# A change to a kernel

A Trainium2 kernel in Tile for eight cores. Each change is traced through the code before it is run; then its result is given, and at the end why.

## The inputs

From the reference program:

~~~python
D_MODEL = 1024
BATCH = 1
SEQ = 512
DEPTH = 2
GRID_W = 64
CTX_LEN = 256
N_MIXERS = 2
N_MLA_LAYERS = (DEPTH + N_MIXERS - 1) // N_MIXERS
N_POOL_LAYERS = DEPTH // N_MIXERS
MLA_HEADS = 8
QK_NOPE_DIM = 128
QK_ROPE_DIM = 64
V_HEAD_DIM = 128
Q_LORA_RANK = 384
KV_LORA_RANK = 256
MLA_IN_DIM = Q_LORA_RANK + KV_LORA_RANK + QK_ROPE_DIM
ROPE_THETA = 10000.0
Q_BLOCK = 128
POOL_WINDOWS = (2, 4, 8, 16)
N_POOL_GROUPS = 4
POOL_GROUP_DIM = D_MODEL // N_POOL_GROUPS
PEER_HEADS = 8
PEER_N_KEYS = 128
PEER_N_EXPERTS = PEER_N_KEYS * PEER_N_KEYS
PEER_QUERY_DIM = 256
PEER_HALF = PEER_QUERY_DIM // 2
PEER_TOPK = 16
PEER_BLOCK = 128
LN_EPS = 1e-5
RMS_EPS = 1e-6
DEEPNORM_ALPHA = (2.0 * DEPTH) ** 0.25
DEEPNORM_BETA = (8.0 * DEPTH) ** -0.25
N_MOD = 6
kernel_name = "hybrid_mla_pool_peer_prefix_dit"
~~~

The reference program's inputs, by name, type and shape, before any split over the cores:

~~~text
x: bfloat16 [1, 512, 1024]
c: bfloat16 [1, 1024]
ctx: bfloat16 [1, 256, 1024]
c_ctx: bfloat16 [1024]
w_mod: bfloat16 [2, 1024, 6144]
b_mod: bfloat16 [2, 6144]
ln_g: bfloat16 [2, 2, 1024]
ln_b: bfloat16 [2, 2, 1024]
mla_w_in: bfloat16 [1, 1024, 704]
mla_q_norm: bfloat16 [1, 384]
mla_kv_norm: bfloat16 [1, 256]
mla_w_uq: bfloat16 [1, 384, 1536]
mla_w_ukv: bfloat16 [1, 256, 2048]
mla_w_o: bfloat16 [1, 1024, 1024]
pool_w_in: bfloat16 [1, 1024, 1024]
pool_w_grp: bfloat16 [1, 4, 256, 256]
pool_scale: bfloat16 [1, 1024]
pool_w_out: bfloat16 [1, 1024, 1024]
peer_w_q: bfloat16 [2, 1024, 2048]
peer_k1: bfloat16 [2, 8, 128, 128]
peer_k2: bfloat16 [2, 8, 128, 128]
peer_u: bfloat16 [2, 16384, 1024]
peer_v: bfloat16 [2, 16384, 1024]
~~~

## The kernel

This version passes the check below.

~~~python
import numpy as np
from concourse import bass, mybir
from concourse.masks import make_identity
AF = mybir.ActivationFunctionType
OP = mybir.AluOpType
AX = mybir.AxisListType
BF = mybir.dt.bfloat16
F32 = mybir.dt.float32
I32 = mybir.dt.int32
GRP = [list(range(8))]
KB = 1024
ALPHA = (2.0 * 2) ** 0.25
CORES = ("core_a", "core_b", "hbm")
def input_shard_spec():
    return {
        "x": (None, CORES, None),
        "ctx": (None, CORES, None),
        "mla_w_uq": (None, None, CORES),
        "mla_w_ukv": (None, None, CORES),
        "peer_u": (None, CORES, None),
        "peer_v": (None, CORES, None),
    }
def _rope_tables():
    rows_n = 512 // 64
    row = np.repeat(np.arange(rows_n), 64).astype(np.float32)
    col = np.tile(np.arange(64), rows_n).astype(np.float32)
    freqs = (10000.0 ** (-np.arange(16, dtype=np.float32) / 16)).astype(np.float32)
    ang = np.concatenate([row[:, None] * freqs, col[:, None] * freqs], axis=-1).astype(np.float32)
    return np.cos(ang).astype(np.float32), np.sin(ang).astype(np.float32)
def _tables():
    cos, sin = _rope_tables()
    kt = np.zeros((8, 128, 96), np.float32)
    kt[:, 0:64, 64:] = 2.0
    for r in range(8):
        c, s = 2 * cos[64 * r:64 * r + 64].T, 2 * sin[64 * r:64 * r + 64].T
        kt[r, :, :64] = np.concatenate([c, c, s, s], axis=0)
    qt = np.concatenate([cos.T, cos.T, sin.T, sin.T], axis=0).astype(np.float32)
    full = np.zeros((4, 512, 512), np.float32)
    for g, w in enumerate((2, 4, 8, 16)):
        for t in range(512):
            lo, hi = max(t - w // 2, 0), min(t + w // 2, 512)
            full[g, lo:hi, t] += 1.0 / (hi - lo)
            full[g, t, t] -= 1.0
    own = np.zeros((8, 128, 256), np.float32)
    hA0 = np.zeros((8, 128, 256), np.float32)
    hA1 = np.zeros((8, 128, 256), np.float32)
    hB = np.zeros((8, 64, 256), np.float32)
    hC = np.zeros((8, 64, 256), np.float32)
    for r in range(8):
        for g in range(4):
            blk = full[g][:, 64 * r:64 * r + 64]
            o = blk[64 * r:64 * r + 64]
            own[r, 0:64, g * 64:g * 64 + 64] = o
            own[r, 64:128, g * 64:g * 64 + 64] = o
            for q in range(8):
                if q == r:
                    continue
                first = blk[64 * q:64 * q + 8]
                last = blk[64 * q + 56:64 * q + 64]
                hA0[r, q * 16:q * 16 + 8, g * 64:g * 64 + 64] = last
                hA1[r, q * 16 + 8:q * 16 + 16, g * 64:g * 64 + 64] = first
                hB[r, q * 8:q * 8 + 8, g * 64:g * 64 + 64] = first
                hC[r, q * 8:q * 8 + 8, g * 64:g * 64 + 64] = last
    x0 = np.concatenate([own[:, 0:64], hB], axis=1)
    x1 = np.concatenate([hC, own[:, 64:128]], axis=1)
    pb = np.concatenate([x0, x1, hA0, hA1], axis=2)
    pair = np.zeros((128, 128), np.float32)
    for p in range(128):
        for q in range(128):
            if p % 64 == q % 64:
                pair[p, q] = 0.5
    iota7 = np.broadcast_to(np.arange(128, dtype=np.int32)[None], (128, 128)).copy()
    return kt, qt, pb, pair, iota7
def kernel(tc, ins, outs):
    nc = tc.nc
    V, S, P, T = nc.vector, nc.scalar, nc.gpsimd, nc.tensor
    kt_np, qt_np, pb_np, pair_np, iota7_np = _tables()
    ktab = nc.inline_tensor(kt_np, name="ktab")
    qtab = nc.inline_tensor(qt_np, name="qtab")
    pbtab = nc.inline_tensor(pb_np, name="pbtab")
    pairtab = nc.inline_tensor(pair_np, name="pairtab")
    iotatab = nc.inline_tensor(iota7_np, name="iotatab")
    eyetab = nc.inline_tensor(np.eye(128, dtype=np.float32), name="eyetab")
    pid = nc.gpsimd.partition_id()
    from contextlib import ExitStack
    st = ExitStack()
    R = st.enter_context(tc.sbuf_pool(name="R", bufs=1))
    SP_ = st.enter_context(tc.sbuf_pool(name="small", bufs=1))
    PS = st.enter_context(tc.psum_pool(name="ps", bufs=4))
    ET = mybir.EngineType
    st.enter_context(tc.manual_schedule(engines={ET.PE, ET.Activation, ET.DVE, ET.SP, ET.Pool}))
    SYNC = mybir.DependencyInfo(mybir.DependencyClass.Sync, mybir.DependencyReason.DATA)
    def rt(shape, dt, off, name):
        return R.tile(shape, dt, offset=off, name=name)
    def sm(shape, dt, name, **kw):
        return SP_.tile(shape, dt, name=name, **kw)
    def psA(shape=(128, 512), dt=F32, name="psa"):
        return PS.tile(list(shape), dt, tag="a", name=name)
    def psT(shape=(128, 512), dt=F32, name="pst"):
        return PS.tile(list(shape), dt, tag="t", name=name)
    dma = nc.sync.dma_start
    chain = []
    def bulk(out, in_, after=None, depth=3):
        i = dma(out=out, in_=in_)
        if len(chain) >= depth:
            tc.add_manual_dep(i.ins, chain[-depth].ins.name, SYNC)
        if after is not None:
            tc.add_manual_dep(i.ins, after.ins.name, SYNC)
        chain.append(i)
        return i
    def bcast(out, src, **kw):
        with tc.collective(replica_groups=GRP, shared_outs=[out], sems=1) as cc:
            inc = cc.remote_dma_broadcast_einops(out, src, remote_sem=cc.sems[0], **kw)
            cc.wait_inc(cc.sems[0], inc, acquire=[out])
    oA, oB, oC, oD, oF, oG, oH, oI, oJ, oK = [k * KB for k in (0, 32, 64, 96, 112, 128, 144, 160, 168, 172)]
    def newton(y, b, nh, steps, wide):
        for _ in range(steps):
            if wide:
                V.tensor_mul(b, y, y)
                V.tensor_mul(b, b, nh)
            else:
                V.scalar_tensor_tensor(out=b, in0=y, scalar=nh, in1=y, op0=OP.mult, op1=OP.mult)
            V.scalar_tensor_tensor(out=y, in0=b, scalar=1.5, in1=y, op0=OP.add, op1=OP.mult)
    def rsqrt(out, x, sign, eps, w, steps):
        a = SP_.tile([128, w], F32, tag=f"rsa{w}", name="rsa")
        b = SP_.tile([128, w], F32, tag=f"rsb{w}", name="rsb")
        nh = SP_.tile([128, w], F32, tag=f"rsc{w}", name="rsc")
        V.tensor_scalar(out=a[:], in0=x, scalar1=sign, scalar2=eps, op0=OP.mult, op1=OP.add)
        V.tensor_scalar(out=nh[:], in0=x, scalar1=-0.5 * sign, scalar2=-0.5 * eps, op0=OP.mult, op1=OP.add)
        V.tensor_scalar(out=b[:].bitcast(I32), in0=a[:].bitcast(I32), scalar1=1, scalar2=None, op0=OP.logical_shift_right)
        V.tensor_scalar(out=out.bitcast(I32), in0=b[:].bitcast(I32), scalar1=-1.0, scalar2=float(0x5F3759DF), op0=OP.mult, op1=OP.add)
        newton(out, b[:], nh[:], steps, w > 1)
    def warm_pe(n, ps_of=psT):
        ps = ps_of([128, 256], F32, "warmp")
        for _ in range(n):
            T.matmul(ps[:], lhsT=idb[:], rhs=idf[:].bitcast(BF), start=True, stop=True)
    idb = sm([128, 128], BF, "idb")
    idf = sm([128, 128], F32, "idf")
    pairm = sm([128, 128], F32, "pairm")
    iob = sm([128, 128], BF, "iob")
    onesf = sm([128, 128], F32, "onesf")
    V.memset(onesf[:], 1.0)
    onesb = sm([128, 128], BF, "onesb")
    V.memset(onesb[:], 1.0)
    rows = sm([77, 128], BF, "rows")
    rowsb = rt([96, 128], BF, oJ + 2 * KB, "rowsb")
    cc_t = sm([128, 2, 8], BF, "cc_t")
    warm = sm([128, 1], F32, "warm")
    V.memset(warm[:], 0.0)
    nc.scalar.dma_start(out=cc_t[:, 0, :], in_=ins["c"].rearrange("o (p k) -> p (o k)", k=8))
    nc.scalar.dma_start(out=cc_t[:, 1, :], in_=ins["c_ctx"].rearrange("(p k) -> p k", k=8))
    nc.scalar.dma_start(out=idf[:], in_=eyetab[:, :])
    S.activation(warm[:], warm[:], AF.Exp)
    pid_s = nc.sync.partition_id()
    wsrc = ins["w_mod"].rearrange("i (p k) n -> i p k n", k=8)
    wm0a = rt([128, 8, 256], BF, oK, "wm0a")
    for k in range(0, 8, 4):
        dma(out=wm0a[:, k:k + 4, :], in_=wsrc[0][:, k:k + 4, bass.ds(pid_s * 256, 256)])
    x96 = rt([96, 1024], BF, oI, "x96")
    dma(out=x96[0:64, :], in_=ins["x"][0])
    dma(out=x96[64:96, :], in_=ins["ctx"][0])
    dma(out=rowsb[:], in_=ins["b_mod"].rearrange("i (k p) -> (i k) p", p=128))
    w_in = rt([128, 8, 704], BF, oG, "w_in")
    wisrc = ins["mla_w_in"][0].rearrange("(k p) n -> p k n", p=128)
    for k in range(0, 8, 2):
        bulk(w_in[:, k:k + 2, :], wisrc[:, k:k + 2, :], depth=2)
    dma(out=rows[0:32, :], in_=ins["ln_g"].rearrange("i j (k p) -> (i j k) p", p=128))
    dma(out=rows[32:64, :], in_=ins["ln_b"].rearrange("i j (k p) -> (i j k) p", p=128))
    dma(out=rows[64:67, :], in_=ins["mla_q_norm"].rearrange("o (k p) -> (o k) p", p=128))
    dma(out=rows[67:69, :], in_=ins["mla_kv_norm"].rearrange("o (k p) -> (o k) p", p=128))
    dma(out=rows[69:77, :], in_=ins["pool_scale"].rearrange("o (k p) -> (o k) p", p=128))
    xb = rt([128, 512], BF, oJ, "xb")
    dma(out=xb[0:64, :], in_=ins["x"][0][:, 0:512])
    dma(out=xb[64:128, :], in_=ins["x"][0][:, 512:1024])
    dma(out=pairm[:], in_=pairtab[:, :])
    wm0b = rt([128, 8, 512], BF, oF, "wm0b")
    for k in range(0, 8, 2):
        bulk(wm0b[:, k:k + 2, :], wsrc[0][:, k:k + 2, bass.ds(2048 + pid_s * 512, 512)], depth=2)
    ktb = rt([128, 96], F32, oG + 14976, "ktb")
    P.dma_start(out=ktb[:], in_=ktab[bass.ds(pid, 1), :, :].rearrange("o p f -> (o p) f"))
    uqr = rt([128, 3, 192], BF, oG + 11264, "uqr")
    ukv = rt([128, 2, 256], BF, oG + 12416, "ukv")
    qtb = rt([128, 512], F32, oB + 30720, "qtb")
    iota7 = sm([128, 128], I32, "iota7")
    P.iota(iob[:], [[1, 128]], base=0, channel_multiplier=0, allow_small_or_imprecise_dtypes=True)
    ex = sm([128, 2, 8], F32, "ex")
    sil = sm([128, 2, 8], F32, "sil")
    silT = sm([128, 8, 4], BF, "silT")
    S.activation(ex[:], cc_t[:], AF.Exp, scale=-1.0)
    V.tensor_scalar(out=ex[:], in0=ex[:], scalar1=1.0, scalar2=1e38, op0=OP.add, op1=OP.min)
    V.reciprocal(ex[:], ex[:])
    V.tensor_mul(sil[:], ex[:], cc_t[:])
    for q in range(2):
        V.tensor_copy(silT[:, :, 2 * q], sil[:, q, :])
        V.tensor_tensor(out=silT[:, :, 2 * q + 1], in0=sil[:, q, :], in1=silT[:, :, 2 * q], op=OP.subtract)
    V.tensor_copy(idb[:], idf[:])
    def modulation_mm(wm, n, nq, ps_of=psA):
        ps = ps_of([128, n, 2 * nq], F32, "mps")
        for j in range(n):
            for k in range(8):
                T.matmul(ps[:, j, :], lhsT=wm[:, k, j * 128:(j + 1) * 128], rhs=silT[:, k, 0:2 * nq], start=(k == 0), stop=(k == 7))
        return ps
    def modulation(ps, n, nq, bias, name, send=True):
        loc = sm([128, n, 2 * nq], F32, f"modl4{name}")
        modl = sm([128, n, nq], F32, f"modl{name}")
        V.tensor_copy(loc[:], ps[:])
        lv = loc[:].rearrange("p j (q h) -> p j q h", h=2)
        V.tensor_add(modl[:], lv[:, :, :, 0], lv[:, :, :, 1])
        allm = sm([128, 8, n, nq], F32, f"moda{name}")
        ex_ = (allm[:].rearrange("p r j q -> p r (j q)"), modl[:].rearrange("p j q -> p (j q)"))
        if send:
            bcast(*ex_, repeat="R p f -> S p R f")
        av = allm[:].rearrange("p r j q -> p (r j) q")
        def finish():
            V.tensor_tensor(out=av, in0=av, in1=bias.unsqueeze(2).to_broadcast([128, 8 * n, nq]), op=OP.add)
        return (av, finish) if send else (av, finish, ex_)
    psmA = modulation_mm(wm0a, 2, 2)
    xT = psT([128, 8, 64], BF, "xT")
    cT = psT([128, 8, 32], BF, "cT")
    for k in range(8):
        T.transpose(xT[:, k, :], x96[0:64, k * 128:(k + 1) * 128], idb[0:64, 0:64])
        T.transpose(cT[:, k, :], x96[64:96, k * 128:(k + 1) * 128], idb[64:96, 64:96])
    cols = sm([128, 77], F32, "cols")
    bcol = sm([128, 96], F32, "bcol")
    bps = psT([128, 96], BF, "bps")
    T.transpose(bps[:], rowsb[:], idb[0:96, 0:96])
    lng = lambda i, j: cols[:, (i * 2 + j) * 8:(i * 2 + j) * 8 + 8]
    lnb = lambda i, j: cols[:, 32 + (i * 2 + j) * 8:32 + (i * 2 + j) * 8 + 8]
    qg = cols[:, 64:67]
    kvg = cols[:, 67:69]
    psc = cols[:, 69:77]
    modA, finA = modulation(psmA, 2, 2, bcol[:, 0:16], "a")
    V.tensor_copy(bcol[:], bps[:])
    V.tensor_scalar(out=bcol[:, 8:16], in0=bcol[:, 8:16], scalar1=1.0, scalar2=None, op0=OP.add)
    ax = sm([128, 512], F32, "ax")
    hxf = rt([128, 8, 64], F32, oB + 15360, "hxf")
    hcf = rt([128, 8, 32], F32, oB + 17408, "hcf")
    hxh = rt([128, 8, 96], BF, oB + 18432, "hxh")
    hxl = rt([128, 8, 96], BF, oB + 19968, "hxl")
    warm_pe(18, psA)
    finA()
    for kh in range(2):
        ks = slice(kh * 4, kh * 4 + 4)
        for k in range(kh * 4, kh * 4 + 4):
            V.tensor_scalar(out=hxf[:, k, :], in0=xT[:, k, :], scalar1=modA[:, 8 + k, 0:1], scalar2=modA[:, k, 0:1], op0=OP.mult, op1=OP.add)
            S.activation(hcf[:, k, :], cT[:, k, :], AF.Identity, scale=modA[:, 8 + k, 1:2], bias=modA[:, k, 1:2])
        V.tensor_copy(hxh[:, ks, 0:64], hxf[:, ks, :])
        S.copy(hxh[:, ks, 64:96], hcf[:, ks, :])
    for kh in range(2):
        ks = slice(kh * 4, kh * 4 + 4)
        V.tensor_sub(hxl[:, ks, 0:64], hxf[:, ks, :], hxh[:, ks, 0:64])
        P.tensor_sub(hxl[:, ks, 64:96], hcf[:, ks, :], hxh[:, ks, 64:96])
    wkr = rt([128, 8, 128], BF, oF + 12 * KB, "wkr")
    V.tensor_copy(wkr[:, :, 0:64], w_in[:, :, 640:704])
    V.tensor_scalar(out=wkr[:, :, 64:96], in0=w_in[:, :, 672:704], scalar1=-1.0, scalar2=None, op0=OP.mult)
    V.tensor_copy(wkr[:, :, 96:128], w_in[:, :, 640:672])
    zkv = [psA([128, 96], F32, f"zkv{j}") for j in range(2)]
    zkr = psA([128, 96], F32, "zkr")
    zcq = psA([128, 3, 64], F32, "zcq")
    for hl, hx_ in enumerate((hxh, hxl)):
        for k in range(8):
            a = dict(start=(hl == 0 and k == 0), stop=(hl == 1 and k == 7))
            for j in range(2):
                T.matmul(zkv[j][:], lhsT=w_in[:, k, 384 + j * 128:512 + j * 128], rhs=hx_[:, k, :],
                         **a)
            T.matmul(zkr[:], lhsT=wkr[:, k, :], rhs=hx_[:, k, :], **a)
    for j in range(3):
        for hl, hx_ in enumerate((hxh, hxl)):
            for k in range(8):
                T.matmul(zcq[:, j, :], lhsT=w_in[:, k, j * 128:j * 128 + 128], rhs=hx_[:, k, 0:64],
                         start=(hl == 0 and k == 0), stop=(hl == 1 and k == 7))
    cps = psT([128, 77], BF, "cps")
    T.transpose(cps[:], rows[:], idb[0:77, 0:77])
    V.tensor_copy(cols[:], cps[:])
    dma(out=uqr[:], in_=ins["mla_w_uq"][0].rearrange("(k p) n -> p k n", p=128))
    uqx = rt([128, 3, 256], BF, oG + 13440, "uqx")
    sqk = rt([128, 2, 96], F32, oB + 21504, "sqk")
    sqq = rt([128, 3, 64], F32, oB + 22272, "sqq")
    rkq = rt([128, 160], F32, oB + 23040, "rkq")
    krt = rt([128, 96], F32, oB + 23680, "krt")
    kvs = rt([128, 2, 3, 96], BF, oB + 24576, "kvs")
    cqs = rt([128, 2, 3, 64], BF, oB + 25728, "cqs")
    kvf = rt([128, 2, 96], F32, oB + 26496, "kvf")
    cqf = rt([128, 3, 64], F32, oB + 27648, "cqf")
    for j in range(2):
        S.activation(sqk[:, j, :], zkv[j][:], AF.Square, scale=256.0 ** -0.5)
    V.tensor_mul(krt[:], zkr[:], ktb[:])
    S.activation(sqq[:], zcq[:], AF.Square, scale=384.0 ** -0.5)
    ssk = psT([128, 160], F32, "ssk")
    krd = psT([128, 96], F32, "krd")
    for j in range(2):
        T.matmul(ssk[:, 0:96], lhsT=onesf[:], rhs=sqk[:, j, :], start=(j == 0), stop=(j == 1))
    T.matmul(krd[:], lhsT=pairm[:], rhs=krt[:], start=True, stop=True)
    for j in range(3):
        T.matmul(ssk[:, 96:160], lhsT=onesf[:], rhs=sqq[:, j, :], start=(j == 0), stop=(j == 2))
    psmB = modulation_mm(wm0b, 4, 1, psT)
    S.copy(kvs[:, 0, 2, :], krd[:])
    rsqrt(rkq[:], ssk[:], 1.0, 1e-6, 160, 2)
    for j in range(2):
        V.scalar_tensor_tensor(out=kvf[:, j, :], in0=zkv[j][:], scalar=kvg[:, j:j + 1], in1=rkq[:, 0:96], op0=OP.mult, op1=OP.mult)
    S.copy(kvs[:, 0, 0:2, :], kvf[:])
    V.tensor_sub(kvs[:, 1, 2, :], krd[:], kvs[:, 0, 2, :])
    for j in range(3):
        V.scalar_tensor_tensor(out=cqf[:, j, :], in0=zcq[:, j, :], scalar=qg[:, j:j + 1], in1=rkq[:, 96:160], op0=OP.mult, op1=OP.mult)
    V.tensor_sub(kvs[:, 1, 0:2, :], kvf[:], kvs[:, 0, 0:2, :])
    S.copy(cqs[:, 0], cqf[:])
    V.tensor_sub(cqs[:, 1], cqf[:], cqs[:, 0])
    S.mul(ax[:], xb[:], ALPHA)
    modB, finB, exB = modulation(psmB, 4, 1, bcol[:, 16:48], "b", send=False)
    V.tensor_copy(uqx[:, :, 0:192], uqr[:])
    V.tensor_scalar(out=uqx[:, :, 192:224], in0=uqr[:, :, 160:192], scalar1=-1.0, scalar2=None, op0=OP.mult)
    V.tensor_copy(uqx[:, :, 224:256], uqr[:, :, 128:160])
    kva = rt([128, 8, 2, 3, 96], BF, oB, "kva")
    cqa = rt([128, 8, 2, 3, 64], BF, oB + 9216, "cqa")
    with tc.collective(replica_groups=GRP, shared_outs=[kva[:], cqa[:], exB[0]], sems=3) as cc:
        todo = ((kva[:].rearrange("p r h j t -> p r (h j t)"), kvs[:].rearrange("p h j t -> p (h j t)")),
                (cqa[:].rearrange("p r h j t -> p r (h j t)"), cqs[:].rearrange("p h j t -> p (h j t)")), exB)
        incs = [cc.remote_dma_broadcast_einops(o, i_, remote_sem=cc.sems[q], repeat="R p f -> S p R f") for q, (o, i_) in enumerate(todo)]
        for q, o in enumerate((kva[:], cqa[:], exB[0])):
            cc.wait_inc(cc.sems[q], incs[q], acquire=[o])
    dma(out=ukv[:], in_=ins["mla_w_ukv"][0].rearrange("(k p) n -> p k n", p=128))
    dma(out=qtb[:], in_=qtab[:, :])
    dma(out=iota7[:], in_=iotatab[:, :])
    def load_kraw(i, off):
        t = rt([128, 2, 8, 128], BF, off, f"kraw{i}")
        for u_, nm in enumerate(("peer_k1", "peer_k2")):
            bulk(t[:, u_], ins[nm][i].rearrange("h n c -> (h n) c").rearrange("(p j) c -> p j c", j=8))
        return t
    def load_wq(i):
        t = rt([128, 8, 2048], BF, oC, f"wq{i}")
        src = ins["peer_w_q"][i].rearrange("(k p) n -> p k n", p=128)
        for m in range(2):
            for k in range(8):
                bulk(t[:, k, m * 1024:(m + 1) * 1024], src[:, k, m * 1024:(m + 1) * 1024])
        return t
    def load_V(i):
        t = rt([128, 16, 1024], BF, oB, f"V{i}")
        src = ins["peer_v"][i].rearrange("(c p) d -> p c d", p=128)
        for c in range(16):
            bulk(t[:, c, :], src[:, c, :])
        return t
    def stage_U(i, c, off):
        raw = rt([128, 1024], BF, off, f"uraw{i}_{c}")
        bulk(raw[:], ins["peer_u"][i].rearrange("(c p) d -> p c d", p=128)[:, c, :])
        return raw
    def turn_U(i, c, raw, act):
        turn_copy(i, c, turn_mm(raw), act)
    def turn_mm(raw):
        ps = psT([128, 8, 128], BF, "uTp")
        for k in range(8):
            T.transpose(ps[:, k, :], raw[:, k * 128:(k + 1) * 128], idb[:])
        return ps
    def turn_copy(i, c, ps, act):
        if act:
            S.copy(uTs[i][c][:], ps[:])
        else:
            V.tensor_copy(uTs[i][c][:], ps[:])
    def make_kT(i, kraw):
        kT = rt([128, 2, 8, 128], BF, oJ, f"kT{i}")
        for u_ in range(2):
            ps = psT([128, 8, 128], BF, "kTp")
            for j in range(8):
                T.transpose(ps[:, j, :], kraw[:, u_, j, :], idb[:])
            V.tensor_copy(kT[:, u_].rearrange("p h (m j) -> p j (h m)", j=8), ps[:])
        return kT
    uTs = {i: [rt([128, 8, 128], BF, oA + c * 2 * KB, f"uT{i}_{c}") for c in range(16)] for i in range(1)}
    raws = {}
    for c in range(8):
        raws[c] = stage_U(0, c, oD + c * 2 * KB)
    w_o = rt([128, 8, 1024], BF, oH, "w_o")
    wosrc = ins["mla_w_o"][0].rearrange("(k p) n -> p k n", p=128)
    for k in range(8):
        bulk(w_o[:, k, :], wosrc[:, k, :])
    kraw0 = load_kraw(0, oI + 2048)
    wq0 = load_wq(0)
    wm1 = rt([128, 8, 768], BF, oF, "wm1")
    for k in range(0, 8, 2):
        bulk(wm1[:, k:k + 2, :], wsrc[1][:, k:k + 2, bass.ds(pid_s * 768, 768)])
    def stage_more():
        for c in range(8, 16):
            raws[c] = stage_U(0, c, oD + (c - 8) * 2 * KB)
    def diag(col8, name):
        d = SP_.tile([128, 8, 128], BF, tag="diag", name=name)
        for k in range(8):
            V.tensor_scalar(out=d[:, k, :], in0=idb[:], scalar1=col8[:, k], scalar2=None, op0=OP.mult)
        return d
    def gate_diag(col8, name):
        d = rt([128, 2, 8, 128], BF, oA + 24 * KB, name + "d")
        lo = sm([128, 8], F32, name + "l")
        hi = sm([128, 8], BF, name + "h")
        V.tensor_copy(hi[:], col8[:, :, 0])
        V.tensor_sub(lo[:], col8[:, :, 0], hi[:])
        for k in range(8):
            V.tensor_scalar(out=d[:, 0, k, :], in0=idb[:], scalar1=col8[:, k], scalar2=None, op0=OP.mult)
        return d, lo
    def gate_low(dl):
        d, lo = dl
        for k in range(8):
            S.activation(d[:, 1, k, :], idb[:], AF.Copy, scale=lo[:, k:k + 1])
        return d
    def gate_rows(d, name):
        g = rt([128, 1024], F32, oA + 28 * KB, name)
        for h in range(2):
            ps = psT([128, 512], F32, "gps")
            for q in range(2):
                T.matmul(ps[:], lhsT=onesb[:], rhs=d[:, q, h * 4:h * 4 + 4, :], start=(q == 0), stop=(q == 1))
            S.copy(g[:, h * 512:h * 512 + 512], ps[:])
        return g
    def residual_mm(ps):
        T.matmul(ps[:], lhsT=idf[:], rhs=ax[:], start=True, stop=False, skip_group_check=True)
    def ln_rows(i, j):
        g = SP_.tile([128, 512], BF, tag="lnrow", name=f"lng{i}{j}", bufs=4)
        b = SP_.tile([128, 512], BF, tag="lnrow", name=f"lnb{i}{j}", bufs=4)
        for t, nm in ((g, "ln_g"), (b, "ln_b")):
            for h in range(2):
                dma(out=t[h * 64:h * 64 + 64, :], in_=ins[nm][i, j:j + 1, h * 512:h * 512 + 512].to_broadcast([64, 512]))
        return g, b
    def normalise(v, u, fill=None, extra=None, final=None):
        st6 = SP_.tile([128, 6], F32, tag="st6", name="st6", bufs=2)
        mv = SP_.tile([128, 2], F32, tag="mv", name="mv", bufs=2)
        V.bn_stats(st6[:], v[:])
        V.bn_aggr(mv[:], st6[:])
        V.scalar_tensor_tensor(out=mv[:, 1:2], in0=mv[:, 0:1], scalar=mv[:, 0:1], in1=mv[:, 1:2], op0=OP.mult, op1=OP.add)
        ps = psT([128, 2], F32, "lnp")
        T.matmul(ps[:], lhsT=pairm[:], rhs=mv[:], start=True, stop=True)
        if fill:
            fill()
        var = SP_.tile([128, 1], F32, tag="var", name="var", bufs=2)
        rstd = SP_.tile([128, 1], F32, tag="rstd", name="rstd", bufs=2)
        mean = SP_.tile([128, 1], F32, tag="mean", name="mean", bufs=2)
        V.tensor_copy(mean[:], ps[:, 0:1])
        V.scalar_tensor_tensor(out=var[:], in0=mean[:], scalar=mean[:], in1=ps[:, 1:2], op0=OP.mult, op1=OP.subtract)
        if final:
            V.scalar_tensor_tensor(out=u[:], in0=v[:], scalar=mean[:], in1=final[0][:], op0=OP.subtract, op1=OP.mult)
        rsqrt(rstd[:], var[:], -1.0, 1e-5, 1, 2)
        if final:
            V.scalar_tensor_tensor(out=final[2][:], in0=u[:], scalar=rstd[:], in1=final[1][:], op0=OP.mult, op1=OP.add)
            return
        for o in ([u] if extra is None else [extra, u]):
            V.tensor_scalar(out=o[:], in0=v[:], scalar1=mean[:], scalar2=rstd[:], op0=OP.subtract, op1=OP.mult)
    def residual(u, g, b):
        V.scalar_tensor_tensor(out=ax[:], in0=u[:], scalar=ALPHA, in1=g[:], op0=OP.mult, op1=OP.mult)
        V.scalar_tensor_tensor(out=ax[:], in0=b[:], scalar=ALPHA, in1=ax[:], op0=OP.mult, op1=OP.add)
    for c in range(4):
        turn_U(0, c, raws[c], c % 2 == 0)
    warm_pe(8)
    knh = rt([128, 8, 96], BF, oB + 21504, "knh")
    knl = rt([128, 8, 96], BF, oB + 23040, "knl")
    vv = rt([96, 8, 128], BF, oB + 24576, "vv")
    for half in range(2):
        ps = psA([128, 4, 96], F32, "kps")
        n = 0
        for hl in range(2):
            for kk in range(2):
                T.matmul(ps[:], lhsT=ukv[:, kk, 0:128], rhs=kva[:, half * 4:half * 4 + 4, hl, kk, :], start=(n == 0), stop=(n == 3))
                n += 1
        S.copy(knh[:, half * 4:half * 4 + 4, :], ps[:])
        V.tensor_sub(knl[:, half * 4:half * 4 + 4, :], ps[:], knh[:, half * 4:half * 4 + 4, :])
    finB()
    mod0 = dict(g1=modB[:, 0:8], sh2=modB[:, 8:16], sc2=modB[:, 16:24], g2=modB[:, 24:32])
    gd0 = gate_low(gate_diag(mod0["g1"], "gr0"))
    qnh = rt([128, 512], BF, oB + 15360, "qnh")
    qnl = rt([128, 512], BF, oB + 16384, "qnl")
    qrh = rt([128, 512], BF, oB + 17408, "qrh")
    qrl = rt([128, 512], BF, oB + 18432, "qrl")
    qrf = rt([128, 512], F32, oB + 19456, "qrf")
    for part in (0, 1):
        ps = psA([128, 8, 64], F32, "qps")
        n = 0
        for hl in range(2):
            for kk in range(3):
                T.matmul(ps[:], lhsT=uqx[:, kk, part * 128:(part + 1) * 128], rhs=cqa[:, :, hl, kk, :], start=(n == 0), stop=(n == 5))
                n += 1
        pf = ps[:].rearrange("p r t -> p (r t)")
        if part == 0:
            S.copy(qnh[:], pf)
            V.tensor_sub(qnl[:], pf, qnh[:])
        else:
            V.tensor_mul(qrf[:], pf, qtb[:])
            S.copy(qrh[:], qrf[:])
            V.tensor_sub(qrl[:], qrf[:], qrh[:])
    gr0 = gate_rows(gd0, "gr0")
    for h in range(7):
        P.tensor_mul(w_o[:, h, :], w_o[:, h, :], gr0[:])
    scale = 192.0 ** -0.5
    PT = rt([96, 8, 512], BF, oG, "PT")
    oT = rt([128, 512], BF, oB + 28672, "oT")
    mx = sm([128, 4], F32, "mx")
    sme = sm([128, 8], F32, "sme")
    rsum = sm([128, 4], F32, "rsum")
    ops = psT([128, 512], F32, "ops")
    Pts = {}
    def v_proj():
        for half in range(2):
            ps = psT([96, 4, 128], F32, "vps")
            for r in range(4):
                for kk in range(2):
                    T.matmul(ps[:, r, :], lhsT=kva[:, half * 4 + r, 0, kk, :], rhs=ukv[:, kk, 128:256], start=(kk == 0), stop=(kk == 1))
            S.copy(vv[:, half * 4:half * 4 + 4, :], ps[:])
    Ss, m2s = {}, {}
    def att_mm(t):
        q0 = t * 128
        Ss[t] = [psA([128, 4, 96], F32, f"s{t}{b}") for b in range(2)]
        for pairs in (((qnh, 0), (qnh, 1), (qnl, 0)), ((qrh, 2), (qrh, 3), (qrl, 2))):
            for b in range(2):
                for n, (ql, kh) in enumerate(pairs):
                    rhs = {0: knh[:, b * 4:b * 4 + 4, :], 1: knl[:, b * 4:b * 4 + 4, :],
                           2: kva[:, b * 4:b * 4 + 4, 0, 2, :], 3: kva[:, b * 4:b * 4 + 4, 1, 2, :]}[kh]
                    T.matmul(Ss[t][b][:], lhsT=ql[:, q0:q0 + 128], rhs=rhs, start=(ql is qnh and n == 0), stop=(ql is qrl))
    def att_max(t):
        m2 = sm([128, 2], F32, f"m2_{t}")
        for b in range(2):
            V.reduce_max(m2[:, b:b + 1], Ss[t][b][:].rearrange("p r t -> p (r t)"), axis=AX.X)
        V.tensor_scalar(out=mx[:, t:t + 1], in0=m2[:, 0:1], scalar1=m2[:, 1:2], scalar2=-scale, op0=OP.max, op1=OP.mult)
    def att_exp(t):
        Pts[t] = rt([128, 8, 96], BF, oF + 12 * KB + 1536 * (t % 2), f"Pt{t}")
        for b in range(2):
            S.activation(Pts[t][:, b * 4:b * 4 + 4, :], Ss[t][b][:], AF.Exp, bias=mx[:, t:t + 1], scale=scale,
                         accum_out=sme[:, t * 2 + b:t * 2 + b + 1])
    def att_norm(t):
        V.tensor_add(rsum[:, t:t + 1], sme[:, t * 2:t * 2 + 1], sme[:, t * 2 + 1:t * 2 + 2])
        V.reciprocal(rsum[:, t:t + 1], rsum[:, t:t + 1])
        V.tensor_scalar(out=Pts[t][:], in0=Pts[t][:], scalar1=rsum[:, t:t + 1], scalar2=None, op0=OP.mult)
    pps = {}
    def att_turn(t):
        pps[t] = psT([96, 8, 128], BF, "pp")
        for r in range(8):
            T.transpose(pps[t][:, r, :], Pts[t][:, r, :], idb[:])
    def att_copy(t):
        q0 = t * 128
        V.tensor_copy(PT[:, 0:4, q0:q0 + 128], pps[t][:, 0:4, :])
        S.copy(PT[:, 4:8, q0:q0 + 128], pps[t][:, 4:8, :])
    def att_out(t):
        q0 = t * 128
        for r in range(8):
            T.matmul(ops[:, q0:q0 + 128], lhsT=vv[:, r, :], rhs=PT[:, r, q0:q0 + 128], start=(r == 0), stop=(r == 7))
        S.copy(oT[:, q0:q0 + 128], ops[:, q0:q0 + 128])
    att_mm(0); att_max(0); att_exp(0)
    att_mm(1)
    att_max(1); att_norm(0); att_exp(1)
    att_mm(2); att_turn(0); v_proj(); att_max(2); att_copy(0); att_exp(2); att_norm(1)
    att_mm(3); att_out(0); att_turn(1); att_max(3); att_copy(1); att_exp(3); att_norm(2)
    t4 = turn_mm(raws[4])
    att_out(1); att_turn(2); att_copy(2); att_norm(3)
    turn_copy(0, 4, t4, True)
    att_out(2); att_turn(3); att_copy(3)
    t5 = turn_mm(raws[5])
    att_out(3)
    turn_copy(0, 5, t5, True)
    stage_more()
    V.tensor_mul(w_o[:, 7, :], w_o[:, 7, :], gr0[:])
    yps = psA([128, 512], F32, "yps")
    residual_mm(yps)
    oTa = rt([128, 8, 64], BF, oF + 15 * KB, "oTa")
    bcast(oTa[:], oT[:], rearrange="R p (S t) -> S p R t", sizes={"S": 8})
    kT0 = []
    turn_U(0, 6, raws[6], True)
    kT0.append(make_kT(0, kraw0))
    turn_U(0, 7, raws[7], True)
    warm_pe(6)
    for half in range(2):
        for h in range(8):
            T.matmul(yps[half * 64:half * 64 + 64, :], lhsT=oTa[:, h, :], rhs=w_o[:, h, half * 512:half * 512 + 512],
                     start=False, stop=(h == 7), skip_group_check=True)
    Vs = {0: load_V(0)}
    ut = sm([128, 512], F32, "ut")
    def fill_ln0():
        turn_U(0, 8, raws[8], True)
        turn_U(0, 9, raws[9], True)
        warm_pe(14)
    normalise(yps, ut, fill_ln0)
    NG = 2
    TG = 64 // NG
    def peer(i, mod, wq, kT, lnr, hooks):
        A = sm([128, 8], F32, f"hA{i}")
        B = sm([128, 8], F32, f"hB{i}")
        tp = [psT([128, 2, 64], F32, f"utp{q}") for q in range(4)]
        for q in range(4):
            for u_ in range(2):
                j = (q % 2) * 2 + u_
                hs = slice(q // 2 * 64, q // 2 * 64 + 64)
                T.transpose(tp[q][:, u_, :], ut[hs, j * 128:(j + 1) * 128], idf[hs, hs])
        warm_pe(6, psA)
        V.tensor_scalar(out=A[:], in0=mod["sc2"][:, :, 0], scalar1=1.0, scalar2=None, op0=OP.add)
        V.tensor_mul(B[:], lnb(i, 0), A[:])
        V.tensor_add(B[:], B[:], mod["sh2"][:, :, 0])
        V.tensor_mul(A[:], lng(i, 0), A[:])
        hT = SP_.tile([128, 8, 64], BF, tag="hT", name=f"hT{i}")
        for h in range(2):
            for u_ in range(2):
                k = h * 4 + u_
                S.activation(hT[:, k, :], tp[h * 2][:, u_, :], AF.Identity, scale=A[:, k:k + 1], bias=B[:, k:k + 1])
                k = h * 4 + 2 + u_
                V.tensor_scalar(out=hT[:, k, :], in0=tp[h * 2 + 1][:, u_, :], scalar1=A[:, k:k + 1], scalar2=B[:, k:k + 1], op0=OP.mult, op1=OP.add)
        hTa = [rt([128, 8, 4, 64], BF, oI + h * 4 * KB, f"hTa{i}{h}") for h in range(2)]
        with tc.collective(replica_groups=GRP, shared_outs=[h_[:] for h_ in hTa], sems=2) as cc:
            incs = [cc.remote_dma_broadcast_einops(hTa[h][:].rearrange("p r k t -> p r (k t)"), hT[:, h * 4:h * 4 + 4, :].rearrange("p k t -> p (k t)"),
                                                   remote_sem=cc.sems[h], repeat="R p f -> S p R f") for h in range(2)]
            for h in range(2):
                cc.wait_inc(cc.sems[h], incs[h], acquire=[hTa[h][:]])
        qT = rt([128, 16, 64], BF, oF + 12 * KB, f"qT{i}")
        for half in range(2):
            ps = psA([128, 8, 64], F32, "pqps")
            for m in range(8):
                for k in range(8):
                    mm = half * 8 + m
                    T.matmul(ps[:, m, :], lhsT=wq[:, k, mm * 128:(mm + 1) * 128], rhs=hT[:, k, :], start=(k == 0), stop=(k == 7))
            S.copy(qT[:, half * 8:half * 8 + 8, :], ps[:])
        sE = rt([128, 4, 2, 128], F32, oG, f"sE{i}")
        for b in range(2):
            ps = psA([128, 2, 2, 128], F32, "sps")
            for pr in range(2):
                for hh in range(2):
                    for u_ in range(2):
                        head = (b * 2 + pr) * 2 + hh
                        T.matmul(ps[hh * 64:hh * 64 + 64, pr, u_, :], lhsT=qT[:, head * 2 + u_, :], rhs=kT[:, u_, head, :],
                                 start=True, stop=True)
            V.scalar_tensor_tensor(out=sE[:, b * 2:b * 2 + 2].rearrange("p a u n -> p (a u) n").bitcast(I32),
                                   in0=ps[:].rearrange("p a u n -> p (a u) n").bitcast(I32), scalar=-128,
                                   in1=iota7[:].unsqueeze(1).to_broadcast([128, 4, 128]),
                                   op0=OP.bitwise_and, op1=OP.bitwise_or)
        ge = rt([128, 16, 8, 64], BF, oC, f"ge{i}")
        iorep = rt([128, 128, 16], BF, oG + 12 * KB, f"iorep{i}")
        P.iota(iorep[:], [[1, 128], [0, 16]], base=0, channel_multiplier=0, allow_small_or_imprecise_dtypes=True)
        def u_chunk(c):
            hooks.get(c, lambda: None)()
            ps = psA([128, 8, 64], F32, "ups")
            for k in range(8):
                T.matmul(ps[:], lhsT=uTs[i][c][:, k, :], rhs=hTa[k // 4][:, :, k % 4, :], start=(k == 0), stop=(k == 7))
            S.activation(ge[:, c], ps[:], AF.Gelu)
        for c in range(3):
            u_chunk(c)
        tv = sm([128, 4, 2, 16], F32, "tv")
        for pr in range(4):
            srs = [rt([128, 128], F32, oG + 8 * KB + 512 * u_, f"sr{i}_{pr}{u_}") for u_ in range(2)]
            for u_ in range(2):
                V.max(tv[:, pr, u_, 0:8], sE[:, pr, u_, :])
            for u_ in range(2):
                V.match_replace(out=srs[u_][:], in_to_replace=tv[:, pr, u_, 0:8], in_values=sE[:, pr, u_, :], imm_value=-3e38)
            for u_ in range(2):
                V.max(tv[:, pr, u_, 8:16], srs[u_][:])
        ti = sm([128, 4, 2, 16], I32, "ti")
        tvi = tv[:].bitcast(I32)
        V.tensor_scalar(out=ti[:, :, 0, :], in0=tvi[:, :, 0, :], scalar1=127, scalar2=7, op0=OP.bitwise_and, op1=OP.logical_shift_left)
        V.tensor_scalar(out=ti[:, :, 1, :], in0=tvi[:, :, 1, :], scalar1=127, scalar2=None, op0=OP.bitwise_and)
        cd = rt([128, 4, 66], F32, oG + 4096, f"cd{i}")
        ci = rt([128, 4, 66], I32, oG + 6144, f"ci{i}")
        for (o, n1, n2, a0, b0) in ((0, 4, 4, 0, 0), (16, 2, 12, 0, 4), (40, 12, 2, 4, 0), (64, 1, 1, 2, 4), (65, 1, 1, 4, 2)):
            for dst, src, op in ((cd, tv, OP.add), (ci, ti, OP.bitwise_or)):
                V.tensor_tensor(out=dst[:, :, o:o + n1 * n2].rearrange("p a (x y) -> p a x y", x=n1),
                                in0=src[:, :, 0, a0:a0 + n1].unsqueeze(3).to_broadcast([128, 4, n1, n2]),
                                in1=src[:, :, 1, b0:b0 + n2].unsqueeze(2).to_broadcast([128, 4, n1, n2]), op=op)
        cdi = cd[:].bitcast(I32)
        V.scalar_tensor_tensor(out=cdi, in0=cdi, scalar=-16384, in1=ci[:], op0=OP.bitwise_and, op1=OP.bitwise_or)
        top = sm([128, 4, 16], F32, "top")
        srs = [rt([128, 66], F32, oG + 9 * KB + 288 * pr, f"sr2{i}_{pr}") for pr in range(4)]
        for pr in range(4):
            V.max(top[:, pr, 0:8], cd[:, pr, :])
        for pr in range(4):
            V.match_replace(out=srs[pr][:], in_to_replace=top[:, pr, 0:8], in_values=cd[:, pr, :], imm_value=-3e38)
        for pr in range(4):
            V.max(top[:, pr, 8:16], srs[pr][:])
        tf = top[:].rearrange("p a j -> p (a j)").bitcast(I32)
        sel = sm([128, 3, 64], BF, "sel")
        kk_i = sm([128, 2, 64], I32, "kk_i")
        V.tensor_scalar(out=kk_i[:, 0, :], in0=tf, scalar1=16383, scalar2=7, op0=OP.bitwise_and, op1=OP.logical_shift_right)
        V.tensor_scalar(out=kk_i[:, 1, :], in0=tf, scalar1=127, scalar2=None, op0=OP.bitwise_and)
        V.tensor_copy(sel[:, 0:2, :], kk_i[:])
        ex_ = sm([128, 4, 16], F32, "ex_")
        sm4 = sm([128, 4], F32, "sm4")
        V.tensor_sub(ex_[:], top[:], top[:, :, 0:1].to_broadcast([128, 4, 16]))
        S.activation(ex_[:], ex_[:], AF.Exp)
        u_chunk(3)
        u_chunk(4)
        V.tensor_reduce(out=sm4[:], in_=ex_[:], axis=AX.X, op=OP.add)
        V.reciprocal(sm4[:], sm4[:])
        V.tensor_mul(sel[:, 2, :].rearrange("p (a j) -> p a j", a=4), ex_[:], sm4[:].unsqueeze(2).to_broadcast([128, 4, 16]))
        jp = psT([128, 3, 64], BF, "jp")
        for q in range(3):
            for hh in range(2):
                T.transpose(jp[hh * 64:hh * 64 + 64, q, :], sel[hh * 64:hh * 64 + 64, q, :], idb[hh * 64:hh * 64 + 64, hh * 64:hh * 64 + 64])
        jT = sm([128, 3, 64], BF, "jT")
        V.tensor_copy(jT[:], jp[:])
        Gr = [rt([128, 8, 16, TG], BF, oC + 16 * KB + g * (16 // NG) * KB, f"Gr{i}_{g}") for g in range(NG)]
        Gs = [rt([128, 8, 16, TG], BF, oD + g * (16 // NG) * KB, f"Gs{i}_{g}") for g in range(NG)]
        def onehots(b):
            O1 = rt([128, 128, 16], BF, oF + (b % 2) * 8 * KB, f"O1_{i}_{b}")
            O2 = rt([128, 128, 16], BF, oF + (b % 2) * 8 * KB + 4 * KB, f"O2_{i}_{b}")
            at = lambda q: jT[:, q, b * 16:b * 16 + 16].unsqueeze(1).to_broadcast([128, 128, 16])
            V.tensor_tensor(out=O2[:], in0=iorep[:], in1=at(1), op=OP.is_equal)
            V.tensor_mul(O2[:, 0:96, :], O2[:, 0:96, :], at(2)[:, 0:96, :])
            P.tensor_mul(O2[:, 96:128, :], O2[:, 96:128, :], at(2)[:, 96:128, :])
            V.tensor_tensor(out=O1[:], in0=iorep[:], in1=at(0), op=OP.is_equal)
            return O1, O2
        def dense(b, O):
            O1, O2 = O
            g, bb = b * 16 // TG, (b * 16) % TG
            Gv = Gs[g][:].rearrange("p s i t -> p (s i) t")
            for q in range(4):
                ps = psT([128, 4, 128], F32, "gps_")
                for t in range(4):
                    T.matmul(ps[:, t, :], lhsT=O2[:, :, q * 4 + t], rhs=O1[:, :, q * 4 + t], start=True, stop=True)
                S.copy(Gv[:, :, bb + q * 4:bb + q * 4 + 4], ps[:].rearrange("p t i -> p i t"))
        def swap(g):
            bcast(Gr[g][:].rearrange("p r i t -> p r (i t)"), Gs[g][:].rearrange("p s i t -> p s (i t)"), rearrange="R p S f -> S p R f")
        def weigh(g, c):
            V.tensor_mul(ge[:, c, :, g * TG:(g + 1) * TG], ge[:, c, :, g * TG:(g + 1) * TG], Gr[g][:, :, c, :])
        u_chunk(5)
        O = [onehots(0)]
        O.append(onehots(1))
        u_chunk(6)
        u_chunk(7)
        dense(0, O[0])
        O.append(onehots(2))
        u_chunk(8)
        dense(1, O[1])
        swap(0)
        O.append(onehots(3))
        u_chunk(9)
        dense(2, O[2])
        u_chunk(10)
        dense(3, O[3])
        swap(1)
        dg = diag(mod["g2"], f"dg{i}")
        residual(ut, *lnr)
        if "mod" in hooks:
            hooks["mod"]()
        for c in range(11, 16):
            u_chunk(c)
        for c in range(16):
            for g in range(NG):
                weigh(g, c)
        if "post" in hooks:
            hooks["post"]()
        Vt = Vs[i]
        yT = rt([128, 8, 512], BF, oH, f"yT{i}")
        out_ps = psT([128, 512], F32, "pyps")
        residual_mm(out_ps)
        pieces = [(0, 1), (2, 3), (4, 5), (6,), (7,)]
        rxs = {}
        def v_piece(kp):
            ks = pieces[kp]
            n = len(ks)
            rxs[kp] = rt([128, 8, n, 64], BF, oH + 8 * KB + ks[0] * KB, f"rx{i}_{kp}")
            for k in ks:
                ps = psA([128, 512], F32, "vps_")
                for c in range(16):
                    T.matmul(ps[:], lhsT=Vt[:, c, k * 128:(k + 1) * 128], rhs=ge[:, c].rearrange("p r t -> p (r t)"),
                             start=(c == 0), stop=(c == 15))
                S.copy(yT[:, k, :], ps[:])
            bcast(rxs[kp][:], yT[:, ks[0]:ks[0] + n, :], rearrange="R p k (S t) -> S p R k t", sizes={"S": 8})
        def merge(kp):
            n = len(pieces[kp])
            ys = SP_.tile([128, n, 64], BF, tag=f"ys{n}", name=f"ys{i}_{kp}", bufs=2)
            with nc.allow_low_precision(reason="summed in f32, rounded once"):
                V.tensor_reduce(out=ys[:], in_=rxs[kp][:].rearrange("p r k t -> p k t r"), axis=AX.X, op=OP.add)
            for k2, k in enumerate(pieces[kp]):
                h, j = k // 4, k % 4
                T.matmul(out_ps[h * 64:h * 64 + 64, j * 128:(j + 1) * 128], lhsT=ys[:, k2, :], rhs=dg[:, k, :],
                         start=False, stop=True, skip_group_check=True)
        def merge_pe(kp):
            for k2, k in enumerate(pieces[kp]):
                h, j = k // 4, k % 4
                for r in range(8):
                    T.matmul(out_ps[h * 64:h * 64 + 64, j * 128:(j + 1) * 128], lhsT=rxs[kp][:, r, k2, :], rhs=dg[:, k, :],
                             start=False, stop=(r == 7), skip_group_check=True)
        for kp in range(5):
            v_piece(kp)
            if 0 < kp < 4:
                merge(kp - 1)
            if "mid" in hooks:
                hooks["mid"](kp)
        merge(3)
        if "tail" in hooks:
            hooks["tail"]()
        merge_pe(4)
        return out_ps
    lnr = ln_rows(0, 0)
    mods = {}
    def hook_turn(c):
        return lambda: turn_U(0, c, raws[c], True)
    hooks = {}
    for c in range(6):
        hooks[c] = hook_turn(c + 10)
    h2 = hooks[2]
    hooks[2] = lambda: (h2(), mods.update(ps=modulation_mm(wm1, 6, 1)))
    def mod_late():
        m, fin = modulation(mods["ps"], 6, 1, bcol[:, 48:96], "l")
        fin()
        mods["m"] = dict(sc1=m[:, 8:16], g1=m[:, 16:24], sh2=m[:, 24:32], sc2=m[:, 32:40], g2=m[:, 40:48])
    hooks["mod"] = mod_late
    late = {}
    def fetch1():
        late["pgr"] = rt([128, 4, 2, 256], BF, oK, "pgr")
        bulk(late["pgr"][:], ins["pool_w_grp"][0].rearrange("g (u p) d -> p g u d", p=128))
        late["pw_in"] = rt([128, 8, 1024], BF, oG, "pw_in")
        late["pw_out"] = rt([128, 8, 1024], BF, oF, "pw_out")
        for nm, key in (("pool_w_in", "pw_in"), ("pool_w_out", "pw_out")):
            src = ins[nm][0].rearrange("(k p) n -> p k n", p=128)
            for k in range(8):
                bulk(late[key][:, k, :], src[:, k, :])
        late["kraw"] = load_kraw(1, oK + 6 * KB)
        for c in range(16):
            raws[16 + c] = stage_U(1, c, oC + 16 * KB + c * 2 * KB)
    def mid0(kp):
        if kp == 0:
            late["gd1"] = gate_diag(mods["m"]["g1"], "gr1")
        if kp == 1:
            late["gr1"] = gate_rows(gate_low(late["gd1"]), "gr1")
        if kp in (1, 2):
            for k in range(4 * kp - 4, 4 * kp):
                P.tensor_mul(late["pw_out"][:, k, :], late["pw_out"][:, k, :], late["gr1"][:])
    def tail0():
        uTs[1] = [rt([128, 8, 128], BF, oA + c * 2 * KB, f"uT1_{c}") for c in range(16)]
        for c in range(3):
            turn_U(1, c, raws[16 + c], c % 2)
    hooks["post"] = fetch1
    hooks["mid"] = mid0
    hooks["tail"] = tail0
    pbt = rt([128, 1024], BF, oK + 4 * KB, "pbt")
    P.dma_start(out=pbt[:], in_=pbtab[bass.ds(pid, 1), :, :].rearrange("o p f -> (o p) f"))
    yp = peer(0, mod0, wq0, kT0[0], lnr, hooks)
    mod1 = mods["m"]
    lnr = ln_rows(0, 1)
    X0 = rt([128, 512], BF, oI + 6144, "X0")
    X1 = SP_.tile([128, 512], BF, tag="hT", name="X1")
    hA_ = rt([128, 512], BF, oI + 7168, "hA_")
    ub = rt([128, 512], BF, oI + 5120, "ub")
    def fill_ln1():
        for c in range(3, 6):
            turn_U(1, c, raws[16 + c], True)
        warm_pe(12)
    normalise(yp, ut, fill_ln1, ub)
    wq1 = load_wq(1)
    with tc.collective(replica_groups=GRP, shared_outs=[hA_[:], X0[64:128, :], X1[0:64, :]], sems=3) as cc:
        todo = ((hA_[:], ub[56:72, :]), (X0[64:128, :], ub[0:8, :]), (X1[0:64, :], ub[120:128, :]))
        incs = [cc.remote_dma_broadcast_einops(o, i_, remote_sem=cc.sems[q], repeat="R p f -> S (R p) f") for q, (o, i_) in enumerate(todo)]
        for q, (o, i_) in enumerate(todo):
            cc.wait_inc(cc.sems[q], incs[q], acquire=[o])
    V.tensor_copy(X0[0:64, :], ub[0:64, :])
    S.copy(X1[64:128, :], ub[64:128, :])
    Vs[1] = load_V(1)
    kT1 = []
    pc = sm([128, 8], F32, "pc")
    V.tensor_scalar(out=pc[:], in0=mod1["sc1"][:, :, 0], scalar1=1.0, scalar2=None, op0=OP.add)
    V.tensor_mul(pc[:], pc[:], lng(0, 1))
    for c in range(6, 8):
        turn_U(1, c, raws[16 + c], c % 2)
    warm_pe(4)
    residual(ut, *lnr)
    pT = rt([128, 8, 4, 64], BF, oI, "pT")
    for k in range(8):
        h, j = k // 4, k % 4
        ps = psA([128, 256], F32, "plps")
        js = slice(j * 128, (j + 1) * 128)
        T.matmul(ps[:], lhsT=(X1 if h else X0)[:, js], rhs=pbt[:, h * 256:h * 256 + 256], start=True, stop=False)
        T.matmul(ps[:], lhsT=hA_[:, js], rhs=pbt[:, 512 + h * 256:768 + h * 256], start=False, stop=True)
        if k % 2:
            V.tensor_scalar(out=pT[:, k].rearrange("p g t -> p (g t)"), in0=ps[:], scalar1=pc[:, k:k + 1], scalar2=None, op0=OP.mult)
        else:
            S.activation(pT[:, k].rearrange("p g t -> p (g t)"), ps[:], AF.Copy, scale=pc[:, k:k + 1])
    yps1 = psT([128, 512], F32, "yps1")
    residual_mm(yps1)
    kT1.append(make_kT(1, late["kraw"]))
    zgT = rt([128, 8, 64], BF, oI + 4096, "zgT")
    y1T = rt([128, 8, 64], BF, oI + 5120, "y1T")
    pw_in, pgr, pw_out = late["pw_in"], late["pgr"], late["pw_out"]
    ps = psA([128, 8, 64], F32, "zgps")
    for c in range(8):
        for k in range(8):
            T.matmul(ps[:, c, :], lhsT=pw_in[:, k, c * 128:(c + 1) * 128], rhs=pT[:, k, c // 2, :], start=(k == 0), stop=(k == 7))
    S.copy(zgT[:], ps[:])
    ps = psA([128, 8, 64], F32, "y1ps")
    for c in range(8):
        g, dc = c // 2, c % 2
        for u_ in range(2):
            T.matmul(ps[:, c, :], lhsT=pgr[:, g, u_, dc * 128:(dc + 1) * 128], rhs=zgT[:, 2 * g + u_, :], start=(u_ == 0), stop=(u_ == 1))
    V.tensor_mul(y1T[:], ps[:], psc.unsqueeze(2).to_broadcast([128, 8, 64]))
    for half in range(2):
        for c in range(8):
            T.matmul(yps1[half * 64:half * 64 + 64, :], lhsT=y1T[:, c, :], rhs=pw_out[:, c, half * 512:half * 512 + 512],
                     start=False, stop=(c == 7), skip_group_check=True)
    lnr = ln_rows(1, 0)
    def fill_ln2():
        for c in range(8, 11):
            turn_U(1, c, raws[16 + c], True)
        warm_pe(12)
    normalise(yps1, ut, fill_ln2)
    lnf = ln_rows(1, 1)
    yp = peer(1, mod1, wq1, kT1[0], lnr, {c: (lambda c=c: turn_U(1, 11 + c, raws[27 + c], True)) for c in range(5)})
    fo = SP_.tile([128, 512], BF, tag="hT", name="fo")
    normalise(yp, ut, final=(lnf[0], lnf[1], fo))
    fins = [rt([64, 8, 512], BF, oI, "fin0"), rt([64, 8, 512], BF, oF, "fin1")]
    with tc.collective(replica_groups=GRP, shared_outs=[f[:] for f in fins], sems=2) as cc:
        incs = [cc.remote_dma_broadcast_einops(fins[h][:], fo[h * 64:h * 64 + 64, :], remote_sem=cc.sems[h], repeat="R p f -> S p R f") for h in range(2)]
        for h in range(2):
            cc.wait_inc(cc.sems[h], incs[h], acquire=[fins[h][:]])
    for h in range(2):
        dma(out=outs[0][0].rearrange("(r t) d -> t r d", r=8)[:, :, h * 512:h * 512 + 512], in_=fins[h][:])
    st.close()
~~~

## The check

Each version is built for the chip and then run in the instruction-level simulator with its race detector on. The run must end, and the outputs must be finite and agree with the reference within bounds. A version can fail by a data race, a semaphore race, a deadlock, NaN or inf, wrong values, a read of memory that it has not written, or a refusal by the build. The simulator fills memory that was never written with NaN and refuses most reads of bytes that still belong to an earlier tile. Tile gives a tile its slot at its first write; tiles of one tag take their slots in the order in which the code first writes them, while other ready work may be reordered; a deadlock over slots is found when the kernel is built.

## Change 1, to the kernel above

~~~diff
--- before.py
+++ after.py
@@ -373,11 +373,8 @@
         bulk(w_o[:, k, :], wosrc[:, k, :])
     kraw0 = load_kraw(0, oI + 2048)
     wq0 = load_wq(0)
-    wm1 = rt([128, 8, 768], BF, oF, "wm1")
-    for k in range(0, 8, 2):
-        bulk(wm1[:, k:k + 2, :], wsrc[1][:, k:k + 2, bass.ds(pid_s * 768, 768)])
-    def stage_more():
-        for c in range(8, 16):
+    def stage_more(a, b):
+        for c in range(a, b):
             raws[c] = stage_U(0, c, oD + (c - 8) * 2 * KB)
     def diag(col8, name):
         d = SP_.tile([128, 8, 128], BF, tag="diag", name=name)
@@ -547,7 +544,11 @@
     t5 = turn_mm(raws[5])
     att_out(3)
     turn_copy(0, 5, t5, True)
-    stage_more()
+    stage_more(8, 11)
+    wm1 = rt([128, 8, 768], BF, oF, "wm1")
+    for k in range(0, 8, 2):
+        bulk(wm1[:, k:k + 2, :], wsrc[1][:, k:k + 2, bass.ds(pid_s * 768, 768)])
+    stage_more(11, 16)
     V.tensor_mul(w_o[:, 7, :], w_o[:, 7, :], gr0[:])
     yps = psA([128, 512], F32, "yps")
     residual_mm(yps)
@@ -556,8 +557,7 @@
     kT0 = []
     turn_U(0, 6, raws[6], True)
     kT0.append(make_kT(0, kraw0))
-    turn_U(0, 7, raws[7], True)
-    warm_pe(6)
+    warm_pe(8)
     for half in range(2):
         for h in range(8):
             T.matmul(yps[half * 64:half * 64 + 64, :], lhsT=oTa[:, h, :], rhs=w_o[:, h, half * 512:half * 512 + 512],
@@ -565,9 +565,8 @@
     Vs = {0: load_V(0)}
     ut = sm([128, 512], F32, "ut")
     def fill_ln0():
-        turn_U(0, 8, raws[8], True)
-        turn_U(0, 9, raws[9], True)
-        warm_pe(14)
+        turn_U(0, 7, raws[7], True)
+        warm_pe(17)
     normalise(yps, ut, fill_ln0)
     NG = 2
     TG = 64 // NG
@@ -780,10 +779,10 @@
     def hook_turn(c):
         return lambda: turn_U(0, c, raws[c], True)
     hooks = {}
-    for c in range(6):
-        hooks[c] = hook_turn(c + 10)
-    h2 = hooks[2]
-    hooks[2] = lambda: (h2(), mods.update(ps=modulation_mm(wm1, 6, 1)))
+    for c in range(8):
+        hooks[c] = hook_turn(c + 8)
+    h4 = hooks[4]
+    hooks[4] = lambda: (h4(), mods.update(ps=modulation_mm(wm1, 6, 1)))
     def mod_late():
         m, fin = modulation(mods["ps"], 6, 1, bcol[:, 48:96], "l")
         fin()
~~~

### Trace

**Step 1. The hunks in order.**
- Hunk 1: `wm1` (`rt` at `oF`) and its four `bulk` loads leave their early place; `stage_more` takes `a, b`. Touches the SP queue and the `chain` list.
- Hunk 2: `stage_more(8, 11)`, then `wm1` and its loads, then `stage_more(11, 16)`.
- Hunk 3: `turn_U(0, 7, raws[7], True)` goes from before the `yps` matmuls; `warm_pe(6)` becomes 8. PSUM tag `t`.
- Hunk 4: `fill_ln0` now turns chunk 7 instead of 8 and 9; `warm_pe(17)`.
- Hunk 5: eight turn hooks, `c` to `c + 8`; `modulation_mm(wm1, 6, 1)` moves from hook 2 to hook 4. PSUM tags `t` and `a`.

**Step 2. Is `wm1` placed over live bytes at its new position?** Its size is 8 × 768 × 2 = 12288 B, so it covers `oF` to `oF + 12 KB`. The earlier holder is `wm0b`, 8 KB at `oF`, last read by `modulation_mm(wm0b, 4, 1, psT)`, long before. `wkr` and `Pts` begin at `oF + 12 * KB`, `oTa` at `oF + 15 * KB`, `qT` at `oF + 12 * KB`. None overlaps. The later holders are `O1`/`O2`, first written by `onehots(0)` after `u_chunk(5)`; the reading matmuls come in hook 4, inside `u_chunk(4)`. The reader precedes the overwriter in the code, and PE reaches it without needing anything from `onehots`.

**Step 3. Do the names exist when used?** The lambda `h4` closes over `hooks[4]` as taken before reassignment. `wm1` is bound in the kernel body before `peer` runs, and `mods["ps"]` is set in hook 4 before `hooks["mod"]()` reads it after `u_chunk(10)`. `stage_more` is called only with two arguments.

**Step 4. Is each `uTs[0][c]` written before its chunk reads it?** Chunks 0-3 are turned in the loop, 4 and 5 around attention, 6 after the broadcast, 7 in `fill_ln0`. Hook 0 turns 8, hook 3 turns 11, hook 7 turns 15. `u_chunk(8)` comes after hook 7, so chunk 8 was turned eight hooks earlier and chunk 15 is read at `c = 15`. All sixteen are covered once. Chunks 12-15 lie over `gr0d` (`oA + 24 KB`, 4 KB) and `gr0` (`oA + 28 KB`, 4 KB). The last reads of `gr0` are the products into `w_o`, before the `yps` matmuls, so hooks 4 to 7 come well after.

**Step 5. Raw slots.** `raws[c]` for 8 and up is at `oD + (c - 8) * 2 * KB`: 8 over 0, 11 over 3, 14 over 6, 15 over 7. Chunks 0-5 have been turned when `stage_more` is traced, but 6 and 7 have not. The DMA into `raws[14]` therefore has to be held on SP until the transposes of `raws[6]`, and that into `raws[15]` until those of `raws[7]`. The old slot is released only after every accessor of the tile, so the bytes are not overwritten early. What remains is the question of a cycle.

**Step 6. Can the held SP queue close a cycle?** The new PE order is: `residual_mm(yps)`, turn 6, `make_kT`, `warm_pe(8)`, the sixteen `yps` matmuls, `lnp`, turn 7. SP stops at `raws[15]` until turn 7, and turn 7 is now behind matmuls that read `oTa`, hence behind `bcast(oTa[:], ...)`. Formerly turn 7 did not depend on that broadcast.
If the broadcast were issued from SP, it would sit behind the `raws[15]` load and the kernel would hang. The printed lines do not name the issuing queue of `remote_dma_broadcast_einops`. Two signs point away from SP. The loads on SP are throttled by `tc.add_manual_dep(i.ins, chain[-depth].ins.name, SYNC)`, which would put every broadcast behind bulk traffic. And `V.tensor_mul(w_o[:, 7, :], ...)` relieves Pool of its last product just before the broadcast, which fits an issue from Pool. The question stays open as a risk rather than a finding.

**Step 7. Does PE need any other SP load issued after `raws[15]` before turn 7?** The `yps` matmuls read `w_o`, loaded earlier, and `oTa`. `pairm` and `idf` are early loads. `load_V(0)` and `ln_rows(0, 0)` follow `raws[15]` on SP, but `V0` is first read in `v_piece` and the rows in `residual`, both after turn 7. `load_V(0)` also needs `oT` and `vv` released, by the same broadcast and attention matmuls. Apart from the broadcast's queue, every edge runs forward.

**Step 8. Raw slots against `Gs`.** `Gs[0]` is 8 × 16 × 32 × 2 = 8 KB at `oD`, over `raws[8..11]`; `Gs[1]` is over `raws[12..15]`. `dense(0)` is traced after `u_chunk(7)`, so hooks 0-7 have been issued on PE. The first write to `Gs[0]` is an ACT copy waiting on those transposes, and `Gs[1]` is first written in `dense(2)`. No wait points backwards.

**Step 9. PSUM tag `t`.** In `normalise`, `lnp` is live while `fill_ln0` takes one `uTp` and one `warmp`: three banks, one fewer allocation than before. The four `utp` tiles fill the tag; hook 0's `uTp` waits for the ACT and DVE reads into `hT`, which need only `A` and `B` from `modB`. In the middle, hook 5's `uTp` follows `jp`, freed by `V.tensor_copy(jT[:], jp[:])`, which precedes `onehots` on DVE. Hooks 6 and 7 come before `dense(0)`; their `S.copy` precedes the ACT copies of `dense` in order. Each tile is drained by the next ACT instruction of its kind.

**Step 10. PSUM tag `a`.** `mps` is 6 × 8 chains into [128, 6, 2] fp32, one bank, held from hook 4 to `mod_late`. The `ups` tiles of chunks 4 to 10 pass meanwhile through the other three banks. It is held over seven chunks where it was nine, so the pressure falls. Each `j` column chain starts and finishes before the next, so clearing the bank's bits does not cut an open sum; the Trainium skill says a clear touches bits, not data. The `yps` bank is in another slot.

**Step 11. Do the warm matmuls matter?** Each is a closed write into an unread `warmp` tile from `idb` and `idf`, both written at the start. A changed count alters no value.

**Step 12. Weighing.** No data fault appears: offsets, chunk coverage and reader order all hold. The riskiest new access is the load of `raws[15]` over `raws[7]`, now held until turn 7 behind the `yps` matmuls; the tile's release after `turn_U(0, 7, raws[7], True)` guards the bytes. The only route to failure is a deadlock, should `bcast(oTa[:], ...)` issue from SP, which the printed lines make unlikely. The forecast is a pass.

Verdict before the run: it passes the check (chance of passing: 80 in 100).

### Result

The version passed the check.

## Why change 1 passed

A near version deadlocked:

~~~text
concourse.bass_interp.DeadlockException: Deadlock detected!
Tile pw_in_1815 (needed by I-1817, InstDMACopy from kernel.py::104) is waiting for a slot of tag 'offset=131072 bytes=16384 bufs=1 align_bytes=32' of pool 'R' (bufs=1); live tiles on the bytes of that tag's free slots: iorep0_1250.
Tile O2_0_0_1464 (needed by I-1465, InstTensorTensor from kernel.py::688) is waiting for a slot of tag 'offset=118784 bytes=4096 bufs=1 align_bytes=32' of pool 'R' (bufs=1); live tiles on the bytes of that tag's free slots: wm1_906.
If tiles on the same bytes must be live at the same time, give one of them other bytes, for example with offset= or a larger ring window.
[cut]
~~~

From that version to this one:

~~~diff
--- before.py
+++ after.py
@@ -374,6 +374,6 @@
     kraw0 = load_kraw(0, oI + 2048)
     wq0 = load_wq(0)
-    def stage_more():
-        for c in range(8, 16):
+    def stage_more(a, b):
+        for c in range(a, b):
             raws[c] = stage_U(0, c, oD + (c - 8) * 2 * KB)
     def diag(col8, name):
@@ -545,8 +545,9 @@
     att_out(3)
     turn_copy(0, 5, t5, True)
-    stage_more()
+    stage_more(8, 11)
     wm1 = rt([128, 8, 768], BF, oF, "wm1")
     for k in range(0, 8, 2):
         bulk(wm1[:, k:k + 2, :], wsrc[1][:, k:k + 2, bass.ds(pid_s * 768, 768)])
+    stage_more(11, 16)
     V.tensor_mul(w_o[:, 7, :], w_o[:, 7, :], gr0[:])
     yps = psA([128, 512], F32, "yps")
@@ -781,5 +782,6 @@
     for c in range(8):
         hooks[c] = hook_turn(c + 8)
-    hooks[8] = lambda: ( mods.update(ps=modulation_mm(wm1, 6, 1)))
+    h4 = hooks[4]
+    hooks[4] = lambda: (h4(), mods.update(ps=modulation_mm(wm1, 6, 1)))
     def mod_late():
         m, fin = modulation(mods["ps"], 6, 1, bcol[:, 48:96], "l")
~~~

The place that could break is the reuse of `wm1`'s bytes. `wm1` covers 12288 bytes from `oF` (114688 to 126976). `onehots(0)`, called after `u_chunk(5)`, writes `O2` at offset 118784 and `O1` at 114688, inside that range. Those writes wait until the last reader of `wm1`, `modulation_mm(wm1, 6, 1)` on PE, has run.

In the near version that reader was `hooks[8]`, called at the head of `u_chunk(8)`, behind `dense(0, O[0])` on PE. `dense(0)` reads `O2` and `O1`, so PE waited for `onehots(0)` on DVE, and DVE waited for matmuls queued behind `dense(0)`. The message prints one edge of this cycle: `O2_0_0_1464` waits while `wm1_906` is live. The PE edge is read from the code. The `pw_in_1815` line is likely a consequence, because `iorep0_1250` is released only once the one-hots have read it.

`hooks[4] = lambda: (h4(), mods.update(ps=modulation_mm(wm1, 6, 1)))` puts the reader before `u_chunk(4)`'s matmuls, ahead of `onehots(0)` and `dense(0)`, so no edge points back. The other difference, the split of `stage_more`, only puts the loads of `wm1` ahead of those of `raws[11]` to `raws[15]` on SP and moves no reader of `wm1`. In the earlier passing kernel `hooks[2]` gave the same protection. That a tile waits while another tile on its bytes is live comes from the message; that a tile is released only after all its accessors is Tile's rule.

On a chip. No chip run of this version is shown, and a pass in the simulator leaves that open.

The trace in hindsight. The forecast was right. Step 2 decided it: the reader in hook 4 "precedes the overwriter". Step 12 then named `raws[15]` the riskiest access, while the near run broke at `wm1`.
Step 9, "need only `A` and `B` from `modB`": `A` and `B` also use `lng` and `lnb`, from `cols`. Step 9, "Each tile is drained by the next ACT instruction": `jp` and two of the four `utp` tiles are drained by V.
Step 10, "The `yps` bank is in another slot", is unestablished: `yps` also has tag `a`, and its last read, in `normalise`, precedes `peer`. Step 10's "6 × 8 chains" are six chains of eight matmuls each.
Step 6 guessed about the broadcast's unprinted queue; the pass settles that no cycle forms there in the build, not which queue issues it.

To carry over. When a hook that reads a staged tile moves, check that its matmuls stay ahead, in PE order, of any matmul needing a tile that is written over the staged bytes.
